# A change to a kernel

A Trainium2 kernel in Tile. Each change is traced through the code before it is run; then its result is given, and at the end why.

## The reference

~~~python
import jax, jax.numpy as jnp
from jax import lax
import numpy as np
D_MODEL = 1024
BATCH = 1
SEQ = 2048
DEPTH = 1
CHUNK = 64
Q_BLOCK = 128
N_MIXERS = 2
EPS = 1e-6
NEG_INF = -1e30
N_MEM = 256
MEM_HEADS = 4
MEM_HEAD_DIM = 64
MEM_WIDTH = MEM_HEADS * MEM_HEAD_DIM
POOL_WINDOWS = (2, 4, 8, 16)
POOL_GROUPS = len(POOL_WINDOWS)
POOL_GROUP_DIM = 192
POOL_WIDTH = POOL_GROUPS * POOL_GROUP_DIM
MLA_HEADS = 6
QK_NOPE = 128
QK_ROPE = 64
V_HEAD = 128
Q_LORA = 384
KV_LORA = 256
MLA_WIDTH = MLA_HEADS * V_HEAD
ROPE_THETA = 10000.0
MIX_WIDTH = POOL_WIDTH + MEM_WIDTH
POOL_IN = POOL_WIDTH + MEM_WIDTH + MIX_WIDTH
MLA_IN = Q_LORA + KV_LORA + QK_ROPE + MEM_WIDTH + MIX_WIDTH
N_POOL_LAYERS = (DEPTH + N_MIXERS - 1) // N_MIXERS
N_MLA_LAYERS = DEPTH // N_MIXERS
kernel_name = "hybrid_pool_mla_memory_trunk"
def rms_norm(x, g):
    x32 = x.astype(jnp.float32)
    y = x32 * lax.rsqrt(jnp.mean(x32 * x32, axis=-1, keepdims=True) + EPS)
    return (y * g.astype(jnp.float32)).astype(x.dtype)
def rope_tables(positions):
    inv_freq = ROPE_THETA ** (-(jnp.arange(0, QK_ROPE, 2, dtype=jnp.float32) / QK_ROPE))
    ang = positions.astype(jnp.float32)[..., None] * inv_freq
    return jnp.cos(ang), jnp.sin(ang)
def apply_rope(x, cos, sin):
    x32 = x.astype(jnp.float32)
    x1, x2 = jnp.split(x32, 2, axis=-1)
    out = jnp.concatenate([x1 * cos - x2 * sin, x2 * cos + x1 * sin], axis=-1)
    return out.astype(x.dtype)
def multi_scale_pool(u, w_group, scale):
    b, s, _ = u.shape
    u32 = u.astype(jnp.float32).reshape(b, s, POOL_GROUPS, POOL_GROUP_DIM)
    csum = jnp.cumsum(u32, axis=1)
    t = jnp.arange(s)
    pooled = []
    for gi, w in enumerate(POOL_WINDOWS):
        c = csum[:, :, gi]
        prev = jnp.pad(c, ((0, 0), (w, 0), (0, 0)))[:, :s]
        cnt = jnp.minimum(t + 1, w).astype(jnp.float32)
        pooled.append((c - prev) / cnt[None, :, None])
    mixed = jnp.stack(pooled, axis=2) - u32
    y = jnp.einsum('bsgc,gcd->bsgd', mixed.astype(u.dtype), w_group)
    return y.reshape(b, s, POOL_WIDTH) * scale
def memory_attention(q, mem_k, mem_v):
    b, s = q.shape[:2]
    sc = jnp.einsum('bqhd,bkhd->bhqk', q, mem_k).astype(jnp.float32) * (MEM_HEAD_DIM ** -0.5)
    p = jax.nn.softmax(sc, axis=-1).astype(mem_v.dtype)
    o = jnp.einsum('bhqk,bkhd->bqhd', p, mem_v)
    return o.reshape(b, s, MEM_WIDTH)
def mla_attention(q_nope, q_rope, k_nope, k_rope, v):
    s = q_nope.shape[1]
    scale = (QK_NOPE + QK_ROPE) ** -0.5
    outs = []
    for blk in range(s // Q_BLOCK):
        q0, q1 = blk * Q_BLOCK, (blk + 1) * Q_BLOCK
        kv_end = q1
        sc = (jnp.einsum('bqhd,bkhd->bhqk', q_nope[:, q0:q1], k_nope[:, :kv_end])
              + jnp.einsum('bqhd,bkd->bhqk', q_rope[:, q0:q1], k_rope[:, :kv_end]))
        q_chunk = (q0 + jnp.arange(Q_BLOCK)) // CHUNK
        k_chunk = jnp.arange(kv_end) // CHUNK
        mask = k_chunk[None, :] <= q_chunk[:, None]
        sc = jnp.where(mask, sc.astype(jnp.float32) * scale, NEG_INF)
        p = jax.nn.softmax(sc, axis=-1).astype(v.dtype)
        outs.append(jnp.einsum('bhqk,bkhd->bqhd', p, v[:, :kv_end]))
    return jnp.concatenate(outs, axis=1)
def setup_inputs(seed: int = 0) -> dict:
    key = jax.random.key(seed)
    ks = jax.random.split(key, 20)
    f32 = jnp.float32
    def nrm(k, shape, fan_in):
        return jax.random.normal(k, shape, f32) * (fan_in ** -0.5)
    def gain(k, shape):
        return 1.0 + 0.02 * jax.random.normal(k, shape, f32)
    x = jax.random.normal(ks[0], (BATCH, SEQ, D_MODEL), f32)
    mem = jax.random.normal(ks[1], (BATCH, N_MEM, D_MODEL), f32)
    start = jax.random.randint(ks[2], (BATCH, 1), 0, 4096, dtype=jnp.int32)
    positions = (start + jnp.arange(SEQ, dtype=jnp.int32)[None, :]).astype(jnp.int32)
    return {
        "x": x,
        "mem": mem,
        "positions": positions,
        "norm_g": gain(ks[3], (DEPTH, D_MODEL)),
        "mem_norm_g": gain(ks[4], (D_MODEL,)),
        "w_mem_kv": nrm(ks[5], (DEPTH, D_MODEL, 2 * MEM_WIDTH), D_MODEL),
        "w_out": nrm(ks[6], (DEPTH, MIX_WIDTH, D_MODEL), MIX_WIDTH),
        "pool_w_in": nrm(ks[7], (N_POOL_LAYERS, D_MODEL, POOL_IN), D_MODEL),
        "pool_w_group": nrm(ks[8], (N_POOL_LAYERS, POOL_GROUPS, POOL_GROUP_DIM, POOL_GROUP_DIM), POOL_GROUP_DIM),
        "pool_scale": gain(ks[9], (N_POOL_LAYERS, POOL_WIDTH)),
        "mla_w_in": nrm(ks[10], (N_MLA_LAYERS, D_MODEL, MLA_IN), D_MODEL),
        "mla_q_norm_g": gain(ks[11], (N_MLA_LAYERS, Q_LORA)),
        "mla_w_uq": nrm(ks[12], (N_MLA_LAYERS, Q_LORA, MLA_HEADS * (QK_NOPE + QK_ROPE)), Q_LORA),
        "mla_kv_norm_g": gain(ks[13], (N_MLA_LAYERS, KV_LORA)),
        "mla_w_ukv": nrm(ks[14], (N_MLA_LAYERS, KV_LORA, MLA_HEADS * (QK_NOPE + V_HEAD)), KV_LORA),
        "final_norm_g": gain(ks[15], (D_MODEL,)),
    }
def reference(x, mem, positions, norm_g, mem_norm_g, w_mem_kv, w_out, pool_w_in, pool_w_group,
              pool_scale, mla_w_in, mla_q_norm_g, mla_w_uq, mla_kv_norm_g, mla_w_ukv, final_norm_g):
    b, s, _ = x.shape
    cos, sin = rope_tables(positions)
    mem_n = rms_norm(mem, mem_norm_g)
    h = x
    for i in range(DEPTH):
        j = i // N_MIXERS
        hn = rms_norm(h, norm_g[i])
        mem_kv = jnp.einsum('bnd,de->bne', mem_n, w_mem_kv[i])
        mem_k, mem_v = jnp.split(mem_kv.reshape(b, N_MEM, 2, MEM_HEADS, MEM_HEAD_DIM), 2, axis=2)
        mem_k, mem_v = mem_k[:, :, 0], mem_v[:, :, 0]
        if i % N_MIXERS == 0:
            proj = jnp.einsum('bsd,de->bse', hn, pool_w_in[j])
            u, mq, gate = jnp.split(proj, [POOL_WIDTH, POOL_WIDTH + MEM_WIDTH], axis=-1)
            tok = multi_scale_pool(u, pool_w_group[j], pool_scale[j])
        else:
            proj = jnp.einsum('bsd,de->bse', hn, mla_w_in[j])
            c_q, c_kv, k_rope, mq, gate = jnp.split(
                proj, [Q_LORA, Q_LORA + KV_LORA, Q_LORA + KV_LORA + QK_ROPE,
                       Q_LORA + KV_LORA + QK_ROPE + MEM_WIDTH], axis=-1)
            q = jnp.einsum('bsr,re->bse', rms_norm(c_q, mla_q_norm_g[j]), mla_w_uq[j])
            q = q.reshape(b, s, MLA_HEADS, QK_NOPE + QK_ROPE)
            q_nope, q_rope = q[..., :QK_NOPE], q[..., QK_NOPE:]
            q_rope = apply_rope(q_rope, cos[:, :, None, :], sin[:, :, None, :])
            kv = jnp.einsum('bsr,re->bse', rms_norm(c_kv, mla_kv_norm_g[j]), mla_w_ukv[j])
            kv = kv.reshape(b, s, MLA_HEADS, QK_NOPE + V_HEAD)
            k_nope, v = kv[..., :QK_NOPE], kv[..., QK_NOPE:]
            k_rope = apply_rope(k_rope, cos, sin)
            tok = mla_attention(q_nope, q_rope, k_nope, k_rope, v).reshape(b, s, MLA_WIDTH)
        mem_o = memory_attention(mq.reshape(b, s, MEM_HEADS, MEM_HEAD_DIM), mem_k, mem_v)
        branch = jnp.concatenate([tok.astype(h.dtype), mem_o], axis=-1) * jax.nn.silu(gate)
        h = h + jnp.einsum('bse,ed->bsd', branch, w_out[i])
    return rms_norm(h, final_norm_g)
_drawn_inputs = setup_inputs
def setup_inputs(seed=0):
    import zlib
    import numpy as np
    out = dict(_drawn_inputs(seed))
    spreads = {}
    factors = {'norm_g': 5.063, 'mem_norm_g': 27.433, 'pool_scale': 21.235, 'final_norm_g': 8.17}
    for name, (base, spread) in spreads.items():
        noise = np.random.default_rng([zlib.crc32(name.encode()), seed]).standard_normal(out[name].shape)
        drawn = base * np.exp(spread * noise) if base else spread * noise
        out[name] = __import__('jax').numpy.asarray(drawn.astype(out[name].dtype))
    for name, factor in factors.items():
        out[name] = (out[name] * factor).astype(out[name].dtype)
    return out
~~~

## The kernel

This version passes the check below.

~~~python
from contextlib import ExitStack
import concourse.bass as bass
import concourse.tile as tile
from concourse import mybir
from concourse.masks import make_identity
from concourse._compat import with_exitstack
F32 = mybir.dt.float32
F32R = mybir.dt.float32r
BF16 = mybir.dt.bfloat16
AF = mybir.ActivationFunctionType
ALU = mybir.AluOpType
AX = mybir.AxisListType
P = 128
D = 1024
S = 2048
KT = D // P
BT = 512
NB = S // BT
QT = BT // P
NMEM = 256
GD = 192
NJ = 6
WINDOWS = (2, 4, 8, 16)
HALO = 16
EPS = 1e-6
def _split(nc, hi, lo, src, hi_eng):
    if hi_eng == "pool":
        nc.gpsimd.tensor_scalar(hi, src, 1.0, 1.0, ALU.mult, ALU.mult)
    elif hi_eng == "act":
        nc.scalar.copy(hi, src)
    else:
        nc.vector.tensor_copy(hi, src)
    nc.vector.tensor_tensor(out=lo, in0=src, in1=hi.bitcast(F32), op=ALU.subtract)
def _mm3(nc, ps, ahi, alo, bhi, blo, start, stop):
    nc.tensor.matmul(ps, lhsT=ahi, rhs=bhi, start=start, stop=False)
    nc.tensor.matmul(ps, lhsT=ahi, rhs=blo, start=False, stop=False)
    nc.tensor.matmul(ps, lhsT=alo, rhs=bhi, start=False, stop=stop)
@with_exitstack
def trunk(ctx, tc, x, xT, mem, memT, norm_g, mem_norm_g, w_mem, w_out, w_in, w_uT, w_g, p_scale, final_g,
          cinv, out):
    nc = tc.nc
    pool = lambda name, bufs, **kw: ctx.enter_context(tc.tile_pool(name=name, bufs=bufs, **kw))
    const = pool("const", 1)
    raw = pool("raw", 4)
    whl = pool("whl", 3)
    big = pool("big", 1)
    hp = pool("hp", 8)
    zp = pool("zp", 2)
    sgp = pool("sgp", 2)
    att = pool("att", 2)
    small = pool("small", 4)
    ps_mm = pool("ps_mm", 4, space=bass.MemoryType.PSUM)
    ps_s = pool("ps_s", 2, space=bass.MemoryType.PSUM)
    ps_t = pool("ps_t", 2, space=bass.MemoryType.PSUM)
    dram = pool("dram", 1, space=bass.MemoryType.DRAM)
    wga = hp.tile([P, D], F32, name="h")[:, :4 * GD].rearrange("p (l a e) -> p l a e", l=2, a=2)
    wgb = hp.tile([P, D], F32, name="h")[:, :2 * GD].rearrange("p (a e) -> p a e", a=2)
    psc = hp.tile([P, D], F32, name="h")[:, :4 * GD]
    wus = [big.tile([P, KT, BT], F32, name=n).rearrange("p k t -> p (k t)") for n in ("bh", "bl")]
    wus = [wus[k // 5][:, (k % 5) * 6 * P:(k % 5 + 1) * 6 * P].rearrange("p (g d) -> p g d", g=6) for k in range(KT)]
    for l in range(2):
        nc.sync.dma_start(out=wga[:, l], in_=w_g[l::2, 0:128, :].rearrange("g c e -> c g e"))
        if l == 0:
            nc.sync.dma_start(out=wus[0], in_=w_uT[0])
        nc.sync.dma_start(out=wgb[64 * l:64 * l + 64], in_=w_g[l::2, 128:192, :].rearrange("g c e -> c g e"))
    nc.sync.dma_start(out=psc, in_=p_scale.rearrange("(o f) -> o f", o=1).broadcast_to([P, 4 * GD]))
    for k in range(1, KT):
        nc.sync.dma_start(out=wus[k], in_=w_uT[k])
    w_z = dram.tile([NJ, P, KT, P], F32, name="w_z")
    for k in range(KT):
        zs = whl.tile([P, 4 * GD], F32, name="wlo")
        for l in range(2):
            ps = ps_mm.tile([P, 2, GD], F32, name="mm")
            r = slice(64 * l, 64 * l + 64)
            for a in range(2):
                nc.tensor.matmul(ps[:, a, :], lhsT=wus[k][:, 2 * a + l, :], rhs=wga[:, l, a, :], start=True, stop=False)
                nc.tensor.matmul(ps[:, a, :], lhsT=wus[k][r, 4 + a, :], rhs=wgb[r, a, :], start=False, stop=True)
            by_pair = lambda t: t.rearrange("p (a l e) -> p l a e", a=2, l=2)[:, l]
            nc.vector.tensor_tensor(out=by_pair(zs), in0=ps, in1=by_pair(psc), op=ALU.mult)
        nc.scalar.dma_start(out=w_z[:, :, k, :].rearrange("j p f -> p j f"), in_=zs.rearrange("p (j f) -> p j f", f=P))
    ident = const.tile([P, P], F32, name="ident")
    make_identity(nc, ident)
    gx = const.tile([P, KT], F32, name="gx")
    nc.scalar.dma_start(out=gx, in_=norm_g)
    half = const.tile([P, QT], F32, name="half")
    nc.vector.memset(half, -0.5)
    halo = const.tile([P, NJ, HALO], F32, name="halo")
    nc.vector.memset(halo, 0.0)
    def rstd_of(ssq, n):
        v = small.tile([P, QT], F32, name="var")
        nc.vector.tensor_scalar(v[:, :n], ssq, 1.0 / D, EPS, ALU.mult, ALU.add)
        r = small.tile([P, QT], F32, name="rstd")
        nc.gpsimd.tensor_tensor(out=r[:, :n], in0=v[:, :n], in1=half[:, :n], op=ALU.pow)
        return r
    def sum_sq(src, acc):
        n = src.shape[-1]
        junk = (small.tile([P, BT], BF16, name="junk", bufs=1) if n == BT else
                zp.tile([P, D], BF16, name="rbc", bufs=1))
        nc.scalar.activation(out=junk, in_=src, func=AF.Square, accum_out=acc)
    def bcast_cols(r, n, dst):
        ps = ps_t.tile([P, BT], F32, name="pt")
        for t in range(n):
            rb = small.tile([P, P], F32, name="rb", bufs=2)
            nc.vector.tensor_copy(rb, r[:, t:t + 1].broadcast_to([P, P]))
            nc.tensor.matmul(ps[:, t * P:(t + 1) * P], lhsT=rb, rhs=ident, start=True, stop=True)
        nc.vector.tensor_copy(dst, ps[:, :n * P])
    khi = const.tile([P, 2, 2, NMEM], F32R, name="khi")
    klo = const.tile([P, 2, 2, NMEM], F32R, name="klo")
    vhi = const.tile([P, 2, 2, GD], F32R, name="vhi")
    vlo = const.tile([P, 2, 2, GD], F32R, name="vlo")
    def memory():
        gm = const.tile([P, KT], F32, name="gm")
        nc.scalar.dma_start(out=gm, in_=mem_norm_g)
        ssm = small.tile([P, 2], F32, name="ssm", bufs=1)
        for t in range(2):
            mt = raw.tile([P, D], F32, name="raw")
            nc.sync.dma_start(out=mt, in_=mem[t * P:(t + 1) * P, :])
            sum_sq(mt, ssm[:, t:t + 1])
        rm = rstd_of(ssm, 2)
        rmb = att.tile([P, NMEM], F32, name="pr", bufs=3)
        bcast_cols(rm, 2, rmb)
        nc.vector.tensor_scalar_mul(rmb, rmb, 0.125)
        mts = []
        for c in range(2):
            mt = raw.tile([P, 4, NMEM], F32, name="raw")
            nc.sync.dma_start(out=mt, in_=memT[c])
            nc.vector.tensor_tensor(out=mt, in0=mt, in1=gm[:, 4 * c:4 * c + 4].unsqueeze(2).broadcast_to([P, 4, NMEM]),
                                    op=ALU.mult)
            mts.append(mt)
        pk = [ps_mm.tile([P, NMEM], F32, name="mm") for _ in range(4)]
        for c in range(4):
            wm = raw.tile([P, 2, BT], F32, name="raw")
            nc.sync.dma_start(out=wm, in_=w_mem[c])
            for kk in range(2):
                k = 2 * c + kk
                mk = mts[k // 4][:, k % 4, :]
                for p in range(2):
                    nc.tensor.matmul(pk[p], lhsT=wm[:, kk, p * P:(p + 1) * P], rhs=mk, start=k == 0, stop=k == KT - 1)
                for t in range(2):
                    nc.tensor.matmul(pk[2 + t], lhsT=mk[:, t * P:(t + 1) * P], rhs=wm[:, kk, NMEM:], start=k == 0,
                                     stop=k == KT - 1)
        for p in range(2):
            kf = att.tile([P, NMEM], F32, name="pr", bufs=3)
            nc.vector.tensor_tensor(out=kf, in0=pk[p], in1=rmb, op=ALU.mult)
            for h in range(2):
                r, o = slice(64 * h, 64 * h + 64), slice(64 - 64 * h, 128 - 64 * h)
                _split(nc, khi[r, p, h, :], klo[r, p, h, :], kf[r], "act")
                nc.scalar.dma_start(out=khi[o, p, h, :].bitcast(F32), in_=khi[r, p, h, :].bitcast(F32))
                nc.scalar.dma_start(out=klo[o, p, h, :].bitcast(F32), in_=klo[r, p, h, :].bitcast(F32))
        for v in (vhi, vlo):
            nc.vector.memset(v[:, :, :, 64:128].bitcast(F32), 0.0)
        for t in range(2):
            vf = att.tile([P, NMEM], F32, name="pr", bufs=3)
            nc.vector.tensor_scalar_mul(vf, pk[2 + t], rm[:, t:t + 1])
            src = vf.rearrange("p (a h d) -> p a h d", a=2, h=2)
            for h in range(2):
                o = slice(h * P, h * P + 64)
                _split(nc, vhi[:, t, :, o], vlo[:, t, :, o], src[:, :, h, :], "act")
    def load_w(src, shape):
        wr = raw.tile(shape, F32, name="raw")
        nc.sync.dma_start(out=wr, in_=src)
        hi = whl.tile(shape, F32R, name="whi")
        lo = whl.tile(shape, F32R, name="wlo")
        _split(nc, hi, lo, wr, "pool")
        return hi, lo
    def load_rows(b, t, ss):
        h = hp.tile([P, D], F32, name="h")
        nc.sync.dma_start(out=h, in_=x[b * BT + t * P:b * BT + (t + 1) * P, :])
        sum_sq(h, ss[:, t:t + 1])
        return h
    def row_scale(ss):
        rb = zp.tile([P, BT], F32, name="rbc", bufs=1)
        bcast_cols(rstd_of(ss, QT), QT, rb)
        return rb
    def prep_block(b, rb):
        xh = big.tile([P, KT, BT], F32R, name="xh")
        xl = big.tile([P, KT, BT], F32R, name="xl")
        for c in range(4):
            xr = raw.tile([P, 2, BT], F32, name="raw")
            nc.sync.dma_start(out=xr, in_=xT[b, :, 2 * c:2 * c + 2, :])
            for kk in range(2):
                k = 2 * c + kk
                xk = xr[:, kk, :]
                if b == 0 and kk == 1:
                    nc.gpsimd.tensor_scalar(xk, xk, gx[:, k:k + 1], 1.0, ALU.mult, ALU.mult)
                    nc.gpsimd.tensor_tensor(out=xk, in0=xk, in1=rb, op=ALU.mult)
                else:
                    nc.vector.scalar_tensor_tensor(out=xk, in0=xk, scalar=gx[:, k:k + 1], in1=rb, op0=ALU.mult,
                                                   op1=ALU.mult)
                _split(nc, xh[:, k, :], xl[:, k, :], xr[:, kk, :], "act")
        return xh, xl
    def block(b, hs, xh, xl):
        bh = big.tile([P, KT, BT], F32R, name="bh")
        bl = big.tile([P, KT, BT], F32R, name="bl")
        def project(src):
            hi, lo = load_w(src, [P, KT, P])
            ps = ps_mm.tile([P, BT], F32, name="mm")
            for k in range(KT):
                _mm3(nc, ps, hi[:, k, :], lo[:, k, :], xh[:, k, :], xl[:, k, :], k == 0, k == KT - 1)
            return ps
        def to_branch(prod, e, cols=slice(0, BT)):
            _split(nc, bh[:, e, cols], bl[:, e, cols], prod, "act")
        mq = att.tile([P, 2, 2, BT], F32R, name="mq", bufs=1)
        sg = {}
        y = {}
        probs = {}
        pts = {}
        def mem_query(p):
            ps = project(w_in[p])
            qh = att.tile([P, BT], F32R, name="qh", bufs=1)
            ql = att.tile([P, BT], F32R, name="ql", bufs=1)
            _split(nc, qh, ql, ps, "act")
            for h in range(2):
                r, o = slice(64 * h, 64 * h + 64), slice(64 - 64 * h, 128 - 64 * h)
                nc.scalar.dma_start(out=mq[r, p, h, :].bitcast(F32), in_=qh[r].bitcast(F32))
                nc.scalar.dma_start(out=mq[o, p, h, :].bitcast(F32), in_=ql[r].bitcast(F32))
        def gate(j):
            ps = project(w_in[2 + j])
            sg[j] = sgp.tile([P, BT], F32, name="sg" if j < NJ else "sgm")
            nc.scalar.activation(out=sg[j], in_=ps, func=AF.Silu)
        def pooled(j):
            ps = project(w_z[j])
            z = zp.tile([P, HALO + BT], F32, name="z")
            N = HALO + BT
            nc.scalar.copy(z[:, :HALO], halo[:, j, :])
            nc.scalar.copy(z[:, HALO:], ps)
            if b + 1 < NB:
                nc.scalar.copy(halo[:, j, :], z[:, BT:])
            g0, g1 = (P * j) // GD, (P * j + 64) // GD
            prev, off, sums = z, 0, {}
            for g in range(g1 + 1):
                step = 1 << g
                cur = zp.tile([P, N], F32, name="win", bufs=4)
                rows = slice(0, P) if g <= g0 else slice(64, P)
                a = off + step
                nc.gpsimd.tensor_tensor(out=cur[rows, a:], in0=prev[rows, a:], in1=prev[rows, off:N - step],
                                        op=ALU.add)
                prev, off = cur, a
                sums[g] = cur
            y[j] = z, sums
        def pooled_out(j):
            z, sums = y.pop(j)
            g0, g1 = (P * j) // GD, (P * j + 64) // GD
            yt = sums[g1][:, HALO:]
            for g, rr in ([(g0, slice(0, P))] if g0 == g1 else [(g0, slice(0, 64)), (g1, slice(64, P))]):
                if b == 0:
                    e = small.tile([P, HALO], F32, name="edge")
                    nc.vector.tensor_tensor(out=e[rr], in0=sums[g][rr, HALO:2 * HALO], in1=ci[rr, j, :], op=ALU.mult)
                nc.vector.scalar_tensor_tensor(out=yt[rr], in0=sums[g][rr, HALO:], scalar=1.0 / WINDOWS[g],
                                               in1=z[rr, HALO:], op0=ALU.mult, op1=ALU.subtract)
                if b == 0:
                    nc.vector.tensor_tensor(out=yt[rr, :HALO], in0=e[rr], in1=z[rr, HALO:2 * HALO], op=ALU.subtract)
            nc.vector.tensor_tensor(out=yt, in0=yt, in1=sg[j], op=ALU.mult)
            to_branch(yt, j)
        def scores(i):
            p, t = divmod(i, QT)
            ps = ps_s.tile([P, 2, NMEM], F32, name="sc")
            for h in range(2):
                c = slice(t * P, (t + 1) * P)
                nc.tensor.matmul(ps[:, h, :], lhsT=mq[:, p, h, c], rhs=khi[:, p, h, :], start=True, stop=False)
                nc.tensor.matmul(ps[:, h, :], lhsT=mq[:, p, h, c], rhs=klo[:, p, h, :], start=False, stop=True)
            nm = small.tile([P, 2], F32, name="nm")
            nc.vector.tensor_reduce(out=nm, in_=ps, axis=AX.X, op=ALU.max, negate=True)
            pr = att.tile([P, 2, NMEM], F32, name="pr", bufs=3)
            su = small.tile([P, 2], F32, name="su")
            for h in range(2):
                nc.scalar.activation(out=pr[:, h, :], in_=ps[:, h, :], func=AF.Exp, bias=nm[:, h:h + 1],
                                     accum_out=su[:, h:h + 1])
            rc = small.tile([P, 2], F32, name="rc")
            nc.vector.reciprocal(rc, su)
            for h in range(2):
                nc.vector.tensor_scalar_mul(pr[:, h, :], pr[:, h, :], rc[:, h:h + 1])
            probs[i] = pr
        def transposes(i):
            u, v = divmod(i, 2)
            if v == 0:
                pts[u] = (att.tile([P, 4, NMEM], F32R, name="pth", bufs=1), att.tile([P, 4, NMEM], F32R, name="ptl", bufs=1))
            pr = probs.pop(i)
            ps = ps_t.tile([P, 4, P], F32, name="pt")
            for h in range(2):
                for kt in range(2):
                    nc.tensor.transpose(ps[:, 2 * h + kt, :], pr[:, h, kt * P:(kt + 1) * P], ident)
            c = slice(v * P, (v + 1) * P)
            _split(nc, pts[u][0][:, :, c], pts[u][1][:, :, c], ps, "act")
        def mix_values(u):
            p, hf = divmod(u, 2)
            th, tl = pts.pop(u)
            ps = ps_mm.tile([P, NMEM], F32, name="mm")
            for h in range(2):
                for kt in range(2):
                    w = slice(64 * h, 64 * h + P)
                    n = 2 * h + kt
                    _mm3(nc, ps, vhi[:, kt, p, w], vlo[:, kt, p, w], th[:, n, :], tl[:, n, :], n == 0, n == 3)
            c = slice(hf * NMEM, (hf + 1) * NMEM)
            pm = sg[NJ + p][:, c]
            nc.vector.tensor_tensor(out=pm, in0=ps, in1=pm, op=ALU.mult)
            to_branch(pm, NJ + p, c)
        order = [("q", 0), ("q", 1), ("g", 6), ("g", 7)]
        for j in range(NJ - 1, -1, -1):
            order += [("z", j), ("g", j)]
        for s, (kind, j) in enumerate(order):
            if s == 2 and b == 0:
                memory()
            {"q": mem_query, "g": gate, "z": pooled}[kind](j)
            if s >= 6 and kind == "z":
                pooled_out(j + 1)
            if 0 <= s - 4 < 8:
                transposes(s - 4)
            if s >= 6 and s % 2 == 0 and s < 14:
                mix_values((s - 6) // 2)
            if 0 <= s - 2 < 8:
                scores(s - 2)
            if b + 1 < NB and s >= 11:
                if s == 11:
                    ss = small.tile([P, QT], F32, name="ss")
                    nxt = []
                if s < 15:
                    nxt.append(load_rows(b + 1, s - 11, ss))
                else:
                    rb = row_scale(ss)
        pooled_out(0)
        sso = small.tile([P, 2, QT], F32, name="sso", bufs=2)
        for dh in range(2):
            cols = slice(dh * BT, (dh + 1) * BT)
            pss = [ps_mm.tile([P, BT], F32, name="mm") for _ in range(QT)]
            for group in ((3,), (2,), (1, 0)):
                ws = {c: load_w(w_out[c, dh], [P, 2, BT]) for c in group}
                for t in range(QT):
                    tk = slice(t * P, (t + 1) * P)
                    for c in group:
                        for kk in (1, 0):
                            k = 2 * c + kk
                            _mm3(nc, pss[t], bh[:, k, tk], bl[:, k, tk], ws[c][0][:, kk, :], ws[c][1][:, kk, :],
                                 k == 7, k == 0)
            if dh == 0 and b + 1 < NB:
                nxt = nxt, *prep_block(b + 1, rb)
            for t in range(QT):
                nc.vector.tensor_tensor(out=hs[t][:, cols], in0=pss[t], in1=hs[t][:, cols], op=ALU.add)
                sum_sq(hs[t][:, cols], sso[:, dh, t:t + 1])
        for t in range(QT):
            st = small.tile([P, 1], F32, name="st")
            nc.vector.tensor_tensor(out=st, in0=sso[:, 0, t:t + 1], in1=sso[:, 1, t:t + 1], op=ALU.add)
            ro = rstd_of(st, 1)
            nc.vector.scalar_tensor_tensor(out=hs[t], in0=hs[t], scalar=ro[:, 0:1], in1=gf, op0=ALU.mult,
                                           op1=ALU.mult)
            nc.scalar.dma_start(out=out[b * BT + t * P:b * BT + (t + 1) * P, :], in_=hs[t])
        return nxt if b + 1 < NB else None
    ss0 = small.tile([P, QT], F32, name="ss")
    h0 = [load_rows(0, t, ss0) for t in range(QT)]
    prep = h0, *prep_block(0, row_scale(ss0))
    ci = const.tile([P, NJ, HALO], F32, name="ci")
    nc.scalar.dma_start(out=ci, in_=cinv)
    gf = const.tile([P, D], F32, name="gf")
    nc.scalar.dma_start(out=gf, in_=final_g.rearrange("(o d) -> o d", o=1).broadcast_to([P, D]))
    for b in range(NB):
        prep = block(b, *prep)
def kernel(**inputs):
    import numpy as np
    import concourse.bacc as bacc
    from concourse.bass_utils import run_bass_kernel_spmd as run
    a = {k: np.asarray(v) for k, v in inputs.items()}
    c = np.ascontiguousarray
    x = c(a["x"][0])
    w_in = a["pool_w_in"][0]
    pw = NJ * P
    def tiles(w):
        return w.reshape(KT, P, -1, P).transpose(2, 1, 0, 3)
    ut = w_in[:, :pw].T.reshape(4, GD, KT, P)
    ua = ut[:, :P].transpose(2, 1, 0, 3)
    ub = ut[:, P:].reshape(2, 2 * 64, KT, P).transpose(2, 1, 0, 3)
    rows = np.arange(P)[:, None] + P * np.arange(NJ)[None, :]
    win = np.asarray(WINDOWS, np.float32)[rows // GD]
    cnt = np.minimum(np.arange(1, HALO + 1, dtype=np.float32)[None, None, :], win[:, :, None])
    args = {
        "x": x,
        "xT": c(x.reshape(NB, BT, KT, P).transpose(0, 3, 2, 1)),
        "mem": c(a["mem"][0]),
        "memT": c(a["mem"][0].reshape(NMEM, 2, 4, P).transpose(1, 3, 2, 0)),
        "norm_g": c(a["norm_g"][0].reshape(KT, P).T),
        "mem_norm_g": c(a["mem_norm_g"].reshape(KT, P).T),
        "w_mem": c(a["w_mem_kv"][0].reshape(4, 2, P, 2 * NMEM).transpose(0, 2, 1, 3)),
        "w_out": c(a["w_out"][0].reshape(4, 2, P, 2, BT).transpose(0, 3, 2, 1, 4)),
        "w_in": c(tiles(w_in[:, pw:])),
        "w_uT": c(np.concatenate([ua, ub], axis=2)),
        "w_g": c(a["pool_w_group"][0]),
        "p_scale": c(a["pool_scale"][0]),
        "final_g": c(a["final_norm_g"]),
        "cinv": (1.0 / cnt).astype(np.float32),
    }
    nc = bacc.Bacc("TRN2", target_bir_lowering=False, num_devices=1)
    aps = {k: nc.dram_tensor(f"in_{k}", v.shape, mybir.dt.from_np(v.dtype), kind="ExternalInput").ap()
           for k, v in args.items()}
    aps["out"] = nc.dram_tensor("out_y", (S, D), F32, kind="ExternalOutput").ap()
    with tile.TileContext(nc) as tc:
        trunk(tc, **aps)
    r = run(nc, [{f"in_{k}": v for k, v in args.items()}], core_ids=[0])
    return r.results[0]["out_y"].reshape(1, S, D)
~~~

## The check

Each version is built for the chip and then run in the instruction-level simulator with its race detector on. The run must end, and the outputs must be finite and agree with the reference within bounds. A version can fail by a data race, a semaphore race, a deadlock, NaN or inf, wrong values, a read of memory that it has not written, or a refusal by the build. The simulator fills memory that was never written with NaN and refuses most reads of bytes that still belong to an earlier tile. Tile gives a tile its slot at its first write; tiles of one tag take their slots in the order in which the code first writes them, while other ready work may be reordered; a deadlock over slots is found when the kernel is built.

## Change 1, to the kernel above

~~~diff
--- before.py
+++ after.py
@@ -53,9 +53,9 @@
     ps_s = pool("ps_s", 2, space=bass.MemoryType.PSUM)
     ps_t = pool("ps_t", 2, space=bass.MemoryType.PSUM)
     dram = pool("dram", 1, space=bass.MemoryType.DRAM)
-    wga = hp.tile([P, D], F32, name="h")[:, :4 * GD].rearrange("p (l a e) -> p l a e", l=2, a=2)
-    wgb = hp.tile([P, D], F32, name="h")[:, :2 * GD].rearrange("p (a e) -> p a e", a=2)
-    psc = hp.tile([P, D], F32, name="h")[:, :4 * GD]
+    wga = whl.tile([P, D], F32, name="wlo")[:, :4 * GD].rearrange("p (l a e) -> p l a e", l=2, a=2)
+    wgb = whl.tile([P, D], F32, name="wlo")[:, :2 * GD].rearrange("p (a e) -> p a e", a=2)
+    psc = whl.tile([P, D], F32, name="wlo")[:, :4 * GD]
     wus = [big.tile([P, KT, BT], F32, name=n).rearrange("p k t -> p (k t)") for n in ("bh", "bl")]
     wus = [wus[k // 5][:, (k % 5) * 6 * P:(k % 5 + 1) * 6 * P].rearrange("p (g d) -> p g d", g=6) for k in range(KT)]
     for l in range(2):
@@ -68,7 +68,7 @@
         nc.sync.dma_start(out=wus[k], in_=w_uT[k])
     w_z = dram.tile([NJ, P, KT, P], F32, name="w_z")
     for k in range(KT):
-        zs = whl.tile([P, 4 * GD], F32, name="wlo")
+        zs = wus[k].rearrange("p g d -> p (g d)")
         for l in range(2):
             ps = ps_mm.tile([P, 2, GD], F32, name="mm")
             r = slice(64 * l, 64 * l + 64)
@@ -77,7 +77,7 @@
                 nc.tensor.matmul(ps[:, a, :], lhsT=wus[k][r, 4 + a, :], rhs=wgb[r, a, :], start=False, stop=True)
             by_pair = lambda t: t.rearrange("p (a l e) -> p l a e", a=2, l=2)[:, l]
             nc.vector.tensor_tensor(out=by_pair(zs), in0=ps, in1=by_pair(psc), op=ALU.mult)
-        nc.scalar.dma_start(out=w_z[:, :, k, :].rearrange("j p f -> p j f"), in_=zs.rearrange("p (j f) -> p j f", f=P))
+        nc.scalar.dma_start(out=w_z[:, :, k, :].rearrange("j p f -> p j f"), in_=wus[k])
     ident = const.tile([P, P], F32, name="ident")
     make_identity(nc, ident)
     gx = const.tile([P, KT], F32, name="gx")
@@ -95,10 +95,10 @@
     def sum_sq(src, acc):
         n = src.shape[-1]
         junk = (small.tile([P, BT], BF16, name="junk", bufs=1) if n == BT else
-                zp.tile([P, D], BF16, name="rbc", bufs=1))
+                att.tile([P, D], BF16, name="qh", bufs=1))
         nc.scalar.activation(out=junk, in_=src, func=AF.Square, accum_out=acc)
     def bcast_cols(r, n, dst):
-        ps = ps_t.tile([P, BT], F32, name="pt")
+        ps = ps_mm.tile([P, BT], F32, name="mm")
         for t in range(n):
             rb = small.tile([P, P], F32, name="rb", bufs=2)
             nc.vector.tensor_copy(rb, r[:, t:t + 1].broadcast_to([P, P]))
@@ -112,6 +112,28 @@
         gm = const.tile([P, KT], F32, name="gm")
         nc.scalar.dma_start(out=gm, in_=mem_norm_g)
         ssm = small.tile([P, 2], F32, name="ssm", bufs=1)
+        mhl = big.tile([P, 4, 4, NMEM], F32R, name="bh")
+        for c in range(2):
+            mt = raw.tile([P, 4, NMEM], F32, name="raw")
+            nc.sync.dma_start(out=mt, in_=memT[c])
+            mh, ml = mhl[:, c], mhl[:, 2 + c]
+            for kk in range(4):
+                g = gm[:, 4 * c + kk:4 * c + kk + 1]
+                nc.scalar.mul(mh[:, kk, :], mt[:, kk, :], g)
+                nc.vector.scalar_tensor_tensor(out=ml[:, kk, :], in0=mt[:, kk, :], scalar=g,
+                                               in1=mh[:, kk, :].bitcast(F32), op0=ALU.mult, op1=ALU.subtract)
+        pk = [pl.tile([P, NMEM], F32, name=n) for pl, n in ((ps_s, "sc"), (ps_t, "pt")) for _ in range(2)]
+        for c in range(4):
+            hi, lo = load_w(w_mem[c], [P, 2, BT])
+            for kk in range(2):
+                k = 2 * c + kk
+                mh, ml = mhl[:, k // 4, k % 4, :], mhl[:, 2 + k // 4, k % 4, :]
+                for p in range(2):
+                    w = slice(p * P, (p + 1) * P)
+                    _mm3(nc, pk[p], hi[:, kk, w], lo[:, kk, w], mh, ml, k == 0, k == KT - 1)
+                for t in range(2):
+                    w = slice(t * P, (t + 1) * P)
+                    _mm3(nc, pk[2 + t], mh[:, w], ml[:, w], hi[:, kk, NMEM:], lo[:, kk, NMEM:], k == 0, k == KT - 1)
         for t in range(2):
             mt = raw.tile([P, D], F32, name="raw")
             nc.sync.dma_start(out=mt, in_=mem[t * P:(t + 1) * P, :])
@@ -120,25 +142,6 @@
         rmb = att.tile([P, NMEM], F32, name="pr", bufs=3)
         bcast_cols(rm, 2, rmb)
         nc.vector.tensor_scalar_mul(rmb, rmb, 0.125)
-        mts = []
-        for c in range(2):
-            mt = raw.tile([P, 4, NMEM], F32, name="raw")
-            nc.sync.dma_start(out=mt, in_=memT[c])
-            nc.vector.tensor_tensor(out=mt, in0=mt, in1=gm[:, 4 * c:4 * c + 4].unsqueeze(2).broadcast_to([P, 4, NMEM]),
-                                    op=ALU.mult)
-            mts.append(mt)
-        pk = [ps_mm.tile([P, NMEM], F32, name="mm") for _ in range(4)]
-        for c in range(4):
-            wm = raw.tile([P, 2, BT], F32, name="raw")
-            nc.sync.dma_start(out=wm, in_=w_mem[c])
-            for kk in range(2):
-                k = 2 * c + kk
-                mk = mts[k // 4][:, k % 4, :]
-                for p in range(2):
-                    nc.tensor.matmul(pk[p], lhsT=wm[:, kk, p * P:(p + 1) * P], rhs=mk, start=k == 0, stop=k == KT - 1)
-                for t in range(2):
-                    nc.tensor.matmul(pk[2 + t], lhsT=mk[:, t * P:(t + 1) * P], rhs=wm[:, kk, NMEM:], start=k == 0,
-                                     stop=k == KT - 1)
         for p in range(2):
             kf = att.tile([P, NMEM], F32, name="pr", bufs=3)
             nc.vector.tensor_tensor(out=kf, in0=pk[p], in1=rmb, op=ALU.mult)
@@ -176,24 +179,29 @@
         xh = big.tile([P, KT, BT], F32R, name="xh")
         xl = big.tile([P, KT, BT], F32R, name="xl")
         for c in range(4):
-            xr = raw.tile([P, 2, BT], F32, name="raw")
+            xr = (raw if b else hp).tile([P, 2, BT], F32, name="raw" if b else "h")
             nc.sync.dma_start(out=xr, in_=xT[b, :, 2 * c:2 * c + 2, :])
             for kk in range(2):
                 k = 2 * c + kk
-                xk = xr[:, kk, :]
-                if b == 0 and kk == 1:
-                    nc.gpsimd.tensor_scalar(xk, xk, gx[:, k:k + 1], 1.0, ALU.mult, ALU.mult)
-                    nc.gpsimd.tensor_tensor(out=xk, in0=xk, in1=rb, op=ALU.mult)
+                xk, hi, lo, g = xr[:, kk, :], xh[:, k, :], xl[:, k, :], gx[:, k:k + 1]
+                if rb is None:
+                    nc.scalar.mul(hi, xk, g)
+                    nc.vector.scalar_tensor_tensor(out=lo, in0=xk, scalar=g, in1=hi.bitcast(F32), op0=ALU.mult,
+                                                   op1=ALU.subtract)
                 else:
-                    nc.vector.scalar_tensor_tensor(out=xk, in0=xk, scalar=gx[:, k:k + 1], in1=rb, op0=ALU.mult,
-                                                   op1=ALU.mult)
-                _split(nc, xh[:, k, :], xl[:, k, :], xr[:, kk, :], "act")
+                    nc.vector.scalar_tensor_tensor(out=xk, in0=xk, scalar=g, in1=rb, op0=ALU.mult, op1=ALU.mult)
+                    _split(nc, hi, lo, xk, "act")
         return xh, xl
     def block(b, hs, xh, xl):
-        bh = big.tile([P, KT, BT], F32R, name="bh")
-        bl = big.tile([P, KT, BT], F32R, name="bl")
+        first = [load_w(w_in[p], [P, KT, P]) for p in range(2)]
+        if hs is None:
+            ss = small.tile([P, QT], F32, name="ss")
+            hs = [load_rows(b, t, ss) for t in range(QT)]
+            scale = row_scale(ss)
+        else:
+            scale = None
         def project(src):
-            hi, lo = load_w(src, [P, KT, P])
+            hi, lo = first.pop(0) if first else load_w(src, [P, KT, P])
             ps = ps_mm.tile([P, BT], F32, name="mm")
             for k in range(KT):
                 _mm3(nc, ps, hi[:, k, :], lo[:, k, :], xh[:, k, :], xl[:, k, :], k == 0, k == KT - 1)
@@ -209,6 +217,10 @@
             ps = project(w_in[p])
             qh = att.tile([P, BT], F32R, name="qh", bufs=1)
             ql = att.tile([P, BT], F32R, name="ql", bufs=1)
+            if scale is not None:
+                qf = zp.tile([P, HALO + BT], F32, name="win", bufs=4)[:, :BT]
+                nc.vector.tensor_tensor(out=qf, in0=ps, in1=scale, op=ALU.mult)
+                ps = qf
             _split(nc, qh, ql, ps, "act")
             for h in range(2):
                 r, o = slice(64 * h, 64 * h + 64), slice(64 - 64 * h, 128 - 64 * h)
@@ -217,13 +229,19 @@
         def gate(j):
             ps = project(w_in[2 + j])
             sg[j] = sgp.tile([P, BT], F32, name="sg" if j < NJ else "sgm")
+            if scale is not None:
+                nc.vector.tensor_tensor(out=sg[j], in0=ps, in1=scale, op=ALU.mult)
+                ps = sg[j]
             nc.scalar.activation(out=sg[j], in_=ps, func=AF.Silu)
         def pooled(j):
             ps = project(w_z[j])
             z = zp.tile([P, HALO + BT], F32, name="z")
             N = HALO + BT
             nc.scalar.copy(z[:, :HALO], halo[:, j, :])
-            nc.scalar.copy(z[:, HALO:], ps)
+            if scale is not None:
+                nc.vector.tensor_tensor(out=z[:, HALO:], in0=ps, in1=scale, op=ALU.mult)
+            else:
+                nc.scalar.copy(z[:, HALO:], ps)
             if b + 1 < NB:
                 nc.scalar.copy(halo[:, j, :], z[:, BT:])
             g0, g1 = (P * j) // GD, (P * j + 64) // GD
@@ -299,17 +317,22 @@
         for j in range(NJ - 1, -1, -1):
             order += [("z", j), ("g", j)]
         for s, (kind, j) in enumerate(order):
-            if s == 2 and b == 0:
-                memory()
+            d = s
+            if b == 0:
+                d -= 2
+                if s == 4:
+                    memory()
+            if s == 4:
+                bh, bl = (big.tile([P, KT, BT], F32R, name=n) for n in ("bh", "bl"))
             {"q": mem_query, "g": gate, "z": pooled}[kind](j)
             if s >= 6 and kind == "z":
                 pooled_out(j + 1)
-            if 0 <= s - 4 < 8:
-                transposes(s - 4)
-            if s >= 6 and s % 2 == 0 and s < 14:
-                mix_values((s - 6) // 2)
-            if 0 <= s - 2 < 8:
-                scores(s - 2)
+            if 0 <= d - 4 < 8:
+                transposes(d - 4)
+            if d >= 6 and d % 2 == 0 and d < 14:
+                mix_values((d - 6) // 2)
+            if 0 <= d - 2 < 8:
+                scores(d - 2)
             if b + 1 < NB and s >= 11:
                 if s == 11:
                     ss = small.tile([P, QT], F32, name="ss")
@@ -337,17 +360,18 @@
             for t in range(QT):
                 nc.vector.tensor_tensor(out=hs[t][:, cols], in0=pss[t], in1=hs[t][:, cols], op=ALU.add)
                 sum_sq(hs[t][:, cols], sso[:, dh, t:t + 1])
-        for t in range(QT):
-            st = small.tile([P, 1], F32, name="st")
-            nc.vector.tensor_tensor(out=st, in0=sso[:, 0, t:t + 1], in1=sso[:, 1, t:t + 1], op=ALU.add)
-            ro = rstd_of(st, 1)
-            nc.vector.scalar_tensor_tensor(out=hs[t], in0=hs[t], scalar=ro[:, 0:1], in1=gf, op0=ALU.mult,
-                                           op1=ALU.mult)
-            nc.scalar.dma_start(out=out[b * BT + t * P:b * BT + (t + 1) * P, :], in_=hs[t])
+                if dh == 0:
+                    nc.vector.tensor_scalar(sso[:, 0, t:t + 1], sso[:, 0, t:t + 1], 1.0 / D, EPS, ALU.mult, ALU.add)
+                    continue
+                var, ro = (small.tile([P, 1], F32, name=n) for n in ("varo", "rstdo"))
+                nc.vector.tensor_scalar(var, sso[:, 1, t:t + 1], 1.0 / D, sso[:, 0, t:t + 1], ALU.mult, ALU.add)
+                nc.gpsimd.tensor_tensor(out=ro, in0=var, in1=half[:, :1], op=ALU.pow)
+                for c in ((slice(0, BT), slice(BT, D)) if b == NB - 1 and t == QT - 1 else (slice(0, D),)):
+                    nc.vector.scalar_tensor_tensor(out=hs[t][:, c], in0=hs[t][:, c], scalar=ro, in1=gf[:, c],
+                                                   op0=ALU.mult, op1=ALU.mult)
+                    nc.scalar.dma_start(out=out[b * BT + t * P:b * BT + (t + 1) * P, c], in_=hs[t][:, c])
         return nxt if b + 1 < NB else None
-    ss0 = small.tile([P, QT], F32, name="ss")
-    h0 = [load_rows(0, t, ss0) for t in range(QT)]
-    prep = h0, *prep_block(0, row_scale(ss0))
+    prep = None, *prep_block(0, None)
     ci = const.tile([P, NJ, HALO], F32, name="ci")
     nc.scalar.dma_start(out=ci, in_=cinv)
     gf = const.tile([P, D], F32, name="gf")
~~~

### Trace

1. Hunks in order.
- Weight prologue: `wga`, `wgb`, `psc` move from `hp` tag "h" to `whl` tag "wlo" (3 slots).
- `zs` becomes a view of `wus[k]`, and the store reads `wus[k]`.
- `sum_sq` junk moves to `att` "qh". `bcast_cols` PSUM moves to `ps_mm` "mm".
- `memory()`: `mhl` takes tag "bh", `pk` takes "sc" and "pt", and matmuls are split in three.
- `prep_block`: block 0 uses "h" tiles and no row scale.
- `block`: preloaded `first`, late row loads, and `scale` applied after projection in `mem_query`, `gate` and `pooled`.
- Loop: `d = s - 2` for b == 0, `memory()` at s == 4, and `bh`/`bl` made at s == 4.
- Output tail: `varo`/`rstdo` in `small`, and the last row stored in halves.

2. The "wlo" tag. The three prologue tiles take its 3 slots. The fourth writer is the `lo` of the first `load_w` in block 0. It needs `wga` free, whose last reader is the k = 7 matmul, and that depends on nothing later. Each slot is 1024 fp32, as [P, KT, P] also is. No cycle arises here.

3. `zs = wus[k].rearrange("p g d -> p (g d)")`. Does the l = 0 result land on bytes that l = 1 still reads? `wus[k]` has 6*128 = 768 columns.
- l = 0 matmuls read `wus[k][:, 2 * a + l, :]`, which is g = 0 and 2: columns 0-127 and 256-383. They also read `wus[k][r, 4 + a, :]`, partitions 0-63, columns 512-767.
- The multiply then writes `by_pair(zs)` with l = 0. The column is a*384 + l*192 + e, giving 0-191 and 384-575, on all 128 partitions.
- l = 1 matmuls read g = 1 (columns 128-255), g = 3 (columns 384-511), and partitions 64-127 of columns 512-767.

Overlap: columns 128-191 of g = 1, all of g = 3, and columns 512-575 of the g = 1 remainder on partitions 64-127.

4. Could order rescue those reads? The loop body for l = 0 issues its `tensor_tensor` before the l = 1 matmuls appear in the code. Both touch the same tile, so the tracked dependency is read-after-write: the l = 1 matmuls wait for the multiply. The order is fixed, hence no race, but the operand is the l = 0 product instead of `w_uT`.

By hand for k = 0: for l = 1, a = 1, the lhsT columns 384-511 hold `ps[:, 1, 0:128] * psc`. That is the composed weight of group 2, not the raw group-3 weight. k = 3 uses tile "bh" columns 2304-3071 and k = 7 uses "bl" columns 1536-2303. The same overlap occurs within each, and there is none across k.

5. Size of the error. `pool_scale` carries a factor near 21, so the clobbered entries are about twenty times larger than the weights they replace. All output rows of group 3 and half or more of group 1's are wrong. They flow through `w_z`, `pooled` and `w_out` into every token after the first. All values are finite, since the PSUM inputs and `psc` are written. The final norm keeps them bounded but does not restore them.

6. The store `in_=wus[k]` is [P, 6, 128] against "p j f" with 6 and 128, so shapes agree. By then both l writes have filled columns 0-767, so the store reads only products.

7. `memory()` at s == 4.
- `mhl` is 16*256 = 4096 elements, equal to KT*BT. Its "bh" slot frees once `wus` 0-4 are stored. The new `bh` is first written in `to_branch` at s = 6, after `mhl`'s last matmul read. The closure sees `bh` assigned at s = 4.
- `pk` takes two "sc" and two "pt" banks. `scores(0)` at d = 2 is s = 4, after `memory()`, and `transposes(0)` is at s = 6. `kf` and `vf` read `pk` before either, and `bcast_cols` uses "mm" banks, so nothing waits in a circle.
- `_mm3` starts at k = 0 and stops at k = 7, one group per bank.

8. `prep_block(0, None)`: `hi = xk * g` rounded, `lo = xk * g - hi`, with `gx` loaded earlier. Its four "h" tiles plus four rows of `hs` fill 8 slots. The next block's rows at s = 11-14 reuse the four released ones.

9. `scale` sits in "rbc" with bufs=1. The next writer is `row_scale(ss)` at s = 15, placed after `gate(0)` of that step, the last reader of `scale`. `pooled_out(0)` does not use it. The per-token factor commutes with the projection, and it precedes the halo copy, which reads scaled `z`.

10. "qh" junk is 1024 bf16 = 2048 bytes, equal to 512 fp32. In `memory()` it follows `mem_query(1)`, whose `qh` is only read by already issued DMAs.

11. `first` holds two `whi`/`wlo` pairs of three. Both are popped at s = 0 and 1, before the next `load_w`.

12. Loop bounds for b == 0: the last s = 15 gives d = 13. `scores(7)` is at s = 11, `transposes(7)` at s = 13, `mix_values(3)` at s = 14. All eight run and none is skipped.

13. Tail: the dh = 0 pass leaves sso0/D + EPS, and the dh = 1 pass adds sso1/D. That equals the mean square plus EPS. `ro` is [P, 1], and `pow` on GpSimd touches SBUF only. `gf` is loaded before the first block.

14. Weighing. The slot, bank and lifetime changes all close. Step 3 does not: on every schedule the l = 0 write destroys l = 1 operands, under a dependency that makes the order deterministic. No build refusal or cycle was found ahead of it. The forecast is a run that ends with finite outputs that disagree with the reference.

Verdict before the run: it gives wrong values (chance of passing: 3 in 100).

### Result

The version gave wrong values.

~~~text
output 0 (1, 2048, 1024): relative error 1.373e+00 (under 2e-2 is asked for); farthest at (0, 757, 650): -15.848388671875 for 41.340721130371094
~~~

## Trying a fix

Step 3 found it: the `l = 0` product overwrites `l = 1` operands through `zs`, so wrong `w_z` gives relative error 1.373 against 2e-2, farthest at (0, 757, 650). Repair: issue both halves' matmuls before either multiply, keeping `zs` in `wus[k]`.

~~~diff
--- before.py
+++ after.py
@@ -70,12 +70,14 @@
     for k in range(KT):
         zs = wus[k].rearrange("p g d -> p (g d)")
+        pz = [ps_mm.tile([P, 2, GD], F32, name="mm") for _ in range(2)]
         for l in range(2):
-            ps = ps_mm.tile([P, 2, GD], F32, name="mm")
+            ps = pz[l]
             r = slice(64 * l, 64 * l + 64)
             for a in range(2):
                 nc.tensor.matmul(ps[:, a, :], lhsT=wus[k][:, 2 * a + l, :], rhs=wga[:, l, a, :], start=True, stop=False)
                 nc.tensor.matmul(ps[:, a, :], lhsT=wus[k][r, 4 + a, :], rhs=wgb[r, a, :], start=False, stop=True)
+        for l in range(2):
             by_pair = lambda t: t.rearrange("p (a l e) -> p l a e", a=2, l=2)[:, l]
-            nc.vector.tensor_tensor(out=by_pair(zs), in0=ps, in1=by_pair(psc), op=ALU.mult)
+            nc.vector.tensor_tensor(out=by_pair(zs), in0=pz[l], in1=by_pair(psc), op=ALU.mult)
         nc.scalar.dma_start(out=w_z[:, :, k, :].rearrange("j p f -> p j f"), in_=wus[k])
     ident = const.tile([P, P], F32, name="ident")
~~~

All eight matmuls of a given `k` now precede both multiplies in the code, so each overwrite of `wus[k]` waits for its readers, and the store still follows both writes. Two "mm" tiles are live per `k` out of four slots, so the next `k` has two more and no circle forms. SBUF use is unchanged. The remaining risk is a second numerical fault in the later hunks, hidden behind the large first error; the scale and lifetime arithmetic recounts cleanly. Chance of passing: 91 in 100.

The patched version passed the check.

The run confirms that with all eight matmuls of a `k` ahead of both multiplies the outputs are right; the patched version was not run on a chip. The patch cures the fault. Against the kernel before the change, it gives up the freedom of the l = 0 multiply to run beside the l = 1 matmuls of the same `k`; change 1 already kept these apart, in the wrong order. A separate `zs` tile would also remove the overlap, at the price of the view, but not under tag "wlo": `wga`, `wgb` and `psc` hold its three slots until their last reads at k = 7. No such version was run.

## Why change 1 failed

The deciding rule is Tile's ordering as the code writes it: a later read of the same bytes gets the earlier write. It yields a deterministic wrong operand, which a race detector has no cause to report. Before the change `zs` was its own `whl` tile, which left `wus[k]` intact. A chip would execute the same ordered instructions and be harmed; not run there.

The trace in hindsight. The forecast of wrong values was right, and by the real cause: step 3's overlap decided it, with step 4 showing why no race is reported. Their column ranges hold when recounted.

Step 10 is false in "only read by already issued DMAs": `qh` is also read by the subtraction in `_split`, through `hi.bitcast(F32)`. That read too comes before the junk write in the code, so the conclusion stands.

The trace named no second fault. The patched version keeps the rest of the change and passes, which settles the doubts on "wlo" slots, `mhl`, `pk`, `scale` and the shifted `d` together, for the simulator only; no run tested those hunks alone.

To carry over. When a result buffer becomes a view of an input inside a loop, list the columns and partitions each trip writes and compare them with what the code after that write, in the same trip or a later one, still reads as input; tracked ordering makes such an overlap deterministic, not correct.
